# A change to a kernel

A Trainium2 kernel in Tile. Each change is traced through the code before it is run; then its result is given, and at the end why.

## The inputs

From the reference program:

~~~python
D_MODEL = 1024
BATCH = 1
SEQ = 256
DEPTH = 2
CHUNK = 64
MIX_WIDTH = D_MODEL
RWKV_HEADS = 8
RWKV_HEAD_DIM = 64
RWKV_WIDTH = RWKV_HEADS * RWKV_HEAD_DIM
DECAY_LORA = 64
ICL_LORA = 64
GATE_LORA = 128
RWKV_IN = 3 * RWKV_WIDTH + DECAY_LORA + ICL_LORA + GATE_LORA
RET_HEADS = 4
RET_QK_DIM = 64
RET_V_DIM = 128
RET_QK_WIDTH = RET_HEADS * RET_QK_DIM
RET_V_WIDTH = RET_HEADS * RET_V_DIM
RET_IN = 2 * RET_QK_WIDTH + 2 * RET_V_WIDTH
PROJ_WIDTH = RWKV_IN + RET_IN
D_FF = 2816
ROPE_BASE = 10000.0
NORM_EPS = 1e-6
LN_X_EPS = 64e-5
kernel_name = "hybrid_rwkv7_retnet_macaron_trunk"
_drawn_inputs = setup_inputs
def setup_inputs(seed: int = 0) -> dict:
    key = jax.random.key(seed)
    ks = jax.random.split(key, 32)
    f32 = jnp.float32
    def nrm(k, shape, scale):
        return jax.random.normal(k, shape, f32) * scale
    decay_speed = -7.0 + 5.0 * jnp.linspace(0.0, 1.0, RWKV_WIDTH, dtype=f32) ** 0.85 + 0.5
    return {
        "x": nrm(ks[0], (BATCH, SEQ, D_MODEL), 1.0),
        "ffn1_norm": 1.0 + nrm(ks[1], (DEPTH, D_MODEL), 0.1),
        "ffn1_w_gate": nrm(ks[2], (DEPTH, D_MODEL, D_FF), D_MODEL ** -0.5),
        "ffn1_w_up": nrm(ks[3], (DEPTH, D_MODEL, D_FF), D_MODEL ** -0.5),
        "ffn1_w_down": nrm(ks[4], (DEPTH, D_FF, D_MODEL), D_FF ** -0.5),
        "mix_norm": 1.0 + nrm(ks[5], (DEPTH, D_MODEL), 0.1),
        "w_in": nrm(ks[6], (DEPTH, D_MODEL, PROJ_WIDTH), D_MODEL ** -0.5),
        "shift_mu": jax.random.uniform(ks[7], (DEPTH, RWKV_IN), f32),
        "w0": decay_speed[None, :] + nrm(ks[8], (DEPTH, RWKV_WIDTH), 0.1),
        "w_lora_up": nrm(ks[9], (DEPTH, DECAY_LORA, RWKV_WIDTH), 0.1),
        "a0": nrm(ks[10], (DEPTH, RWKV_WIDTH), 0.1),
        "a_lora_up": nrm(ks[11], (DEPTH, ICL_LORA, RWKV_WIDTH), 0.5 * ICL_LORA ** -0.5),
        "g_lora_up": nrm(ks[12], (DEPTH, GATE_LORA, RWKV_WIDTH), GATE_LORA ** -0.5),
        "k_k": 0.85 + nrm(ks[13], (DEPTH, RWKV_WIDTH), 0.05),
        "k_a": 1.0 + nrm(ks[14], (DEPTH, RWKV_WIDTH), 0.05),
        "r_k": nrm(ks[15], (DEPTH, RWKV_HEADS, RWKV_HEAD_DIM), 0.1),
        "ln_x_w": 1.0 + nrm(ks[16], (DEPTH, RWKV_WIDTH), 0.1),
        "ln_x_b": nrm(ks[17], (DEPTH, RWKV_WIDTH), 0.01),
        "w_out": nrm(ks[18], (DEPTH, MIX_WIDTH, D_MODEL), MIX_WIDTH ** -0.5),
        "ffn2_norm": 1.0 + nrm(ks[19], (DEPTH, D_MODEL), 0.1),
        "ffn2_w_gate": nrm(ks[20], (DEPTH, D_MODEL, D_FF), D_MODEL ** -0.5),
        "ffn2_w_up": nrm(ks[21], (DEPTH, D_MODEL, D_FF), D_MODEL ** -0.5),
        "ffn2_w_down": nrm(ks[22], (DEPTH, D_FF, D_MODEL), D_FF ** -0.5),
        "final_norm": 1.0 + nrm(ks[23], (D_MODEL,), 0.1),
    }
def setup_inputs(seed=0):
    import zlib
    import numpy as np
    out = dict(_drawn_inputs(seed))
    spreads = {}
    factors = {'k_k': 3.041, 'ln_x_b': 8.0}
    for name, (base, spread) in spreads.items():
        noise = np.random.default_rng([zlib.crc32(name.encode()), seed]).standard_normal(out[name].shape)
        drawn = base * np.exp(spread * noise) if base else spread * noise
        out[name] = __import__('jax').numpy.asarray(drawn.astype(out[name].dtype))
    for name, factor in factors.items():
        out[name] = (out[name] * factor).astype(out[name].dtype)
    return out
~~~

## The kernel

This version passes the check below. Parts that the changes do not touch are left out, as marked.

~~~python
import math
from contextlib import ExitStack
import numpy as np
import concourse.bass as bass
import concourse.tile as tile
from concourse import mybir
from concourse._compat import with_exitstack
F32 = mybir.dt.float32
F32R = mybir.dt.float32r
BF16 = mybir.dt.bfloat16
AF = mybir.ActivationFunctionType
ALU = mybir.AluOpType
AX = mybir.AxisListType
PSUM = bass.MemoryType.PSUM
D = 1024
S = 256
P = 128
NT = S // P
KD = D // P
DFF = 2816
NB = DFF // 256
# ... lines 22 to 35 stand in the diff
RH = 4
# ... lines 37 to 60 stand in the diff
        elif len(shape) == 4:
            v = v.rearrange("p (a b c) -> p a b c", a=shape[1], b=shape[2])
        return v
class Trunk:
    def __init__(self, ctx, tc, x, w, vecs, lora, fgain, consts, out):
        self.tc, self.nc = tc, tc.nc
        self.x_d, self.w_d, self.out_d = x, w, out
        self.vecs_d, self.lora_d = vecs, lora
        cp = ctx.enter_context(tc.tile_pool(name="const", bufs=1))
# ... lines 70 to 90 stand in the diff
        nc.gpsimd.memset(self.scan[:, ::CH], 0.0)
        self.fg_d = fgain
        self.rings, self.nsmall = {}, C_SCAN + 256
        self.nhalf = self.few(8, "nhalf")
        nc.vector.memset(self.nhalf, -0.5)
        self.ident = self.c[:, C_ID:C_ID + P]
# ... lines 97 to 106 stand in the diff
        if name not in self.rings:
            self.rings[name] = [0, self.nsmall]
            self.nsmall += n * bufs
            assert self.nsmall <= NBASE
        ring = self.rings[name]
        c = ring[1] + n * (ring[0] % bufs)
        ring[0] += 1
        return self.c[:, c:c + n]
    def layer_vecs(self, l):
        nc = self.nc
        self.v = self.few(NVEC, "vec", 2)
        nc.scalar.dma_start(self.v, self.vecs_d[l])
        self.hv = self.few(22, "hvec", 2)
        nc.vector.tensor_scalar(self.hv[:, 0:14], self.v[:, V_MU:V_MU + 14], -1.0, 1.0, op0=ALU.mult, op1=ALU.add)
        nc.vector.tensor_scalar(self.hv[:, 14:22], self.v[:, V_W0:V_W0 + 8], 0.5, None, op0=ALU.mult)
        self.layer = l
# ... lines 123 to 140 stand in the diff
        nc.tensor.matmul(ps, lhsT=ah, rhs=wl, start=False, stop=False)
        nc.tensor.matmul(ps, lhsT=al, rhs=wh, start=False, stop=stop)
    def split(self, hi, lo, src):
        nc = self.nc
        nc.scalar.activation(hi, src, AF.Copy)
        nc.vector.tensor_tensor(lo, src, hi.bitcast(F32), op=ALU.subtract)
    def rms(self, t, name):
        nc = self.nc
        junk = self.A.get([P, D], "junk", BF16)
        ss = self.few(1, "ss", 4)
        nc.scalar.activation(junk, self.x[t], AF.Square, accum_out=ss)
        ms = self.few(1, "ms", 4)
        nc.vector.tensor_scalar(ms, ss, 1.0 / D, EPS, op0=ALU.mult, op1=ALU.add)
# ... lines 154 to 163 stand in the diff
                k = 4 * g + j
                nc.tensor.transpose(ps[:, j, :], self.x[t][:, k * P:(k + 1) * P], self.ident)
# ... lines 166 to 172 stand in the diff
        self.norm_T(t, col)
        xh, xl, R = self.xh[t], self.xl[t], self.R[t]
        hts = []
        def to_features(hh):
            tr = self.ptr.tile([P, 2, P], F32, name="tr")
            for j in range(2):
                nc.tensor.transpose(tr[:, j, :], hh[:, j * P:(j + 1) * P], self.ident)
            ht = self.A.get([P, 2, 2, P], "ht", F32R)
            self.split(ht[:, 0], ht[:, 1], tr)
            hts.append(ht)
        hh = None
        for b in range(NB):
            ps = self.pgu.tile([P, 512], F32, name="gu")
            for k in range(KD):
                wh, wl = self.weights(base + 2 * b + k // 4, 512 * (k % 4), 512)
# ... lines 188 to 199 left out
        acc = [(self.ppr, self.pch)[t].tile([P, 512], F32, name=("pre", "ch")[t]) for _ in range(2)]
        for b in range(NB):
# ... lines 202 to 204 left out
            for m, (j, n) in enumerate(order):
                wh, wl = self.weights(base + 2 * NB + b, 1024 * j + 512 * n, 512)
# ... lines 207 to 218 left out
    def proj_block(self, t, base, blk):
        h0 = 0 if blk == 0 else 1 + 2 * (blk - 1)
        width = 256 if blk == 0 else 512
        per = 2048 // width
        ps = self.pgu.tile([P, 512], F32, name="gu")
        for h in range(KD // per):
            for j in range(per):
                k = per * h + j
                wh, wl = self.weights(base + h0 + h, width * j, width)
                self.mm3(ps[:, :width], self.xh[t][:, k, :], self.xl[t][:, k, :], wh, wl, k == 0, k == KD - 1)
                if width * (j + 1) % 1024 == 0 and k < KD - 1:
                    yield None
        yield ps
    def shifted(self, t, ps, nblk, mu, stream):
        nc, A = self.nc, self.A
        tok = A.get([P, nblk * P], "tok")
        nc.scalar.activation(tok, ps[:, :nblk * P], AF.Copy, scale=self.R[t])
        tr = self.ptr.tile([P, nblk, P], F32, name="tr")
        for j in range(nblk):
            nc.tensor.transpose(tr[:, j, :], tok[:, j * P:(j + 1) * P], self.ident)
        if t == 0:
            last = self.few(nblk, f"last{stream}").unsqueeze(2)
# ... lines 241 to 244 left out
        for j in range(nblk):
            nc.scalar.activation(d[:, j, :], tr[:, j, :], AF.Copy, scale=self.hv[:, mu + j:mu + j + 1])
            nc.vector.scalar_tensor_tensor(d[:, j, 1:], tr[:, j, 0:P - 1], self.v[:, V_MU + mu + j:V_MU + mu + j + 1],
                                           d[:, j, 1:], op0=ALU.mult, op1=ALU.add)
        if t == 1:
            nc.vector.tensor_tensor(d[:, :, 0:1], d[:, :, 0:1], self.last[stream], op=ALU.add)
        return d
    def vb(self, off, n=P):
        return bc(self.v[:, off:off + 4], [P, 4, n])
    def half_sigmoid(self, out, ps, col):
        nc = self.nc
# ... lines 256 to 270 stand in the diff
        nc.vector.tensor_scalar(m0[:, 1, :], m0[:, 1, :], 0.5, 0.5, op0=ALU.mult, op1=ALU.add)
        zw = self.ppr.tile(full, F32, name="pre")
        za = self.ppr.tile(full, F32, name="pre")
        zg = self.ppr.tile(full, F32, name="pre")
        lw, lg = self.lora
        for p in range(NPAIR):
            nc.tensor.matmul(zw[:, p, :], lhsT=lw[0:64, p * P:(p + 1) * P], rhs=m0[0:64, 0, :], start=True, stop=True)
        for p in range(NPAIR):
            nc.tensor.matmul(za[:, p, :], lhsT=lw[64:128, p * P:(p + 1) * P], rhs=m0[64:128, 0, :], start=True, stop=True)
        for p in range(NPAIR):
            nc.tensor.matmul(zg[:, p, :], lhsT=lg[:, p * P:(p + 1) * P], rhs=m0[:, 1, :], start=True, stop=True)
        sw = A.get(full, "sw")
        self.half_sigmoid(sw, zw, 14)
        a = A.get(full, "a")
        self.half_sigmoid(a, za, 18)
        g = A.get(full, "g")
        ACT(g, zg, AF.Copy)
# ... lines 288 to 307 stand in the diff
        sq = A.get(full, "sq")
        ACT(sq, kk, AF.Square)
        ssp = self.ptr.tile([P, 8], F32, name="tr")
        for p in range(NPAIR):
            nc.tensor.matmul(ssp[:, 2 * p:2 * p + 2], lhsT=sq[:, p, :], rhs=self.c[:, C_SEL:C_SEL + 2], start=True, stop=True)
        ssm = self.few(8, "ssm", 4)
        nc.vector.tensor_scalar(ssm, ssp, 1e-24, None, op0=ALU.max)
        rs = self.few(8, "rs", 4)
        nc.gpsimd.tensor_tensor(rs, ssm, self.nhalf, op=ALU.pow)
        ACT(sq.rearrange("p a (b c) -> p (a b) c", b=2), bc(rs, [P, 8, HD]), AF.Copy)
        rb = self.ptr.tile(full, F32, name="tr")
        for p in range(NPAIR):
            nc.tensor.transpose(rb[:, p, :], sq[:, p, :], self.ident)
        TT(kk, kk, rb, op=ALU.mult)
        kh = A.get(full, "kh")
        STT(kh, a, -1.0, self.vb(V_KA), op0=ALU.add, op1=ALU.mult)
        STT(kh, kh, 1.0, k, op0=ALU.add, op1=ALU.mult)
        TT(a, kk, a, op=ALU.mult)
        bk, ar = [], []
        ipv = ip.rearrange("p (a j) b -> p a j b", j=2)
        prv = pr.rearrange("p (a j) b -> p a j b", j=2)
        def ck(v, j):
# ... lines 330 to 383 stand in the diff
        bps = self.ptr.tile(full, F32, name="tr")
        for p in range(NPAIR):
# ... lines 386 to 412 stand in the diff
        full = [P, 4, P]
        n = 16
        d1 = self.dp.tile([64, n * n], F32, name="d1")
        d2 = self.dp.tile([64, n * n], F32, name="d2")
        quads = "(a b) (s i) -> (b s) a i"
        nc.sync.dma_start(d1.rearrange(quads, b=8, s=n), dg.rearrange("q j p i -> q (j p) i"))
# ... lines 419 to 428 left out
        for w in (2, 4, 8):
            sh = [64, w, w, w]
            for step in range(2):
                for b in range(0, n, 2 * w):
# ... lines 433 to 435 left out
                    lo, hi = slice(b, b + w), slice(b + w, b + 2 * w)
                    left = m[:, lo, hi] if step == 0 else xi[:, lo, lo]
                    right = xi[:, hi, hi] if step == 0 else y
                    TT(p3, left.unsqueeze(2).to_broadcast(sh),
                       right.rearrange("u k j -> u j k").unsqueeze(1).to_broadcast(sh), op=ALU.mult)
                for b in range(0, n, 2 * w):
                    o = b // (2 * w) * w ** 3
                    p3 = prod[0:64, o:o + w ** 3].rearrange("u (i j k) -> u i j k", i=w, j=w)
                    y = yi[:, o // w:o // w + w * w].rearrange("u (i j) -> u i j", i=w)
                    nc.vector.tensor_reduce(y if step == 0 else xi[:, b:b + w, b + w:b + 2 * w], p3, axis=AX.X, op=ALU.add)
# ... lines 446 to 451 stand in the diff
        half = [P, NPAIR, HD]
        tt = []
# ... lines 454 to 473 stand in the diff
                for b in range(0, P, 2 * w):
                    c = b % 64
                    nc.vector.tensor_copy(ei[b:b + w, :, b + w:b + 2 * w], els[j][b:b + w, :, c + w:c + 2 * w])
                ps = mm4(ei, tn[j])
# ... lines 478 to 545 stand in the diff
        nc.vector.tensor_reduce(vr, ysq, axis=AX.X, op=ALU.add)
# ... lines 547 to 566 stand in the diff
        qk = A.get([P, 8, HD], "qk")
        nc.scalar.activation(qk, ps.rearrange("p (a b) -> p a b", a=8), AF.Copy, scale=self.R[t])
        cos = self.c[:, C_COS + 32 * t:C_COS + 32 * t + 32].unsqueeze(1).to_broadcast([P, 16, 32])
        sin = self.c[:, C_SIN + 32 * t:C_SIN + 32 * t + 32].unsqueeze(1).to_broadcast([P, 8, 32])
        rot = A.get([P, 8, HD], "rot")
        TT(rot.rearrange("p a (h b) -> p (a h) b", h=2), qk.rearrange("p a (h b) -> p (a h) b", h=2), cos, op=ALU.mult)
        tmp = A.get([P, 8, HD], "rtmp")
        TT(tmp[:, :, 0:32], qk[:, :, 32:64], sin, op=ALU.mult)
        TT(tmp[:, :, 32:64], qk[:, :, 0:32], sin, op=ALU.mult)
        TT(rot[:, :, 0:32], rot[:, :, 0:32], tmp[:, :, 0:32], op=ALU.subtract)
        TT(rot[:, :, 32:64], rot[:, :, 32:64], tmp[:, :, 32:64], op=ALU.add)
        tr = self.ptr.tile([P, 4, P], F32, name="tr")
        rf = rot.rearrange("p a b -> p (a b)")
        for j in range(4):
# ... lines 581 to 586 stand in the diff
        nc.vector.tensor_scalar(hr, self.R[t], 0.5, None, op0=ALU.mult)
        th = A.get([P, 512], "th")
        nc.scalar.activation(th, ps, AF.Tanh, scale=hr)
# ... lines 590 to 597 stand in the diff
        rmask = self.c[:, C_RET:C_RET + 2 * RH * P].rearrange("p (d b m i) -> p d b m i", d=2, b=2, m=2)
        for jt in range(t + 1):
            for par in range(2):
                ps = self.ptr.tile([P, 2, P], F32, name="tr")
                q = slice(64 * par, 64 * par + 64)
                for m in range(2):
                    nc.tensor.matmul(ps[:, m, :], lhsT=self.qkT[jt][q, 2 + m, :],
                                     rhs=self.qkT[t][q, m, :], start=True, stop=True)
                s = A.get([P, 2, P], "sc")
                nc.vector.tensor_tensor(s, ps, rmask[:, t - jt, par], op=ALU.mult)
                sc[jt, par] = s
        o_ps = self.ptr.tile(full, F32, name="tr")
        for h in range(RH):
            for jt in range(t + 1):
                nc.tensor.matmul(o_ps[:, h, :], lhsT=sc[jt, h % 2][:, h // 2, :],
                                 rhs=self.rv[jt][:, h * P:(h + 1) * P], start=jt == 0, stop=jt == t)
        sq = A.get(full, "rsq")
        ss = self.few(RH, "rss", 4)
        for h in range(RH):
            nc.scalar.activation(sq[:, h, :], o_ps[:, h, :], AF.Square, accum_out=ss[:, h:h + 1])
        nc.vector.tensor_scalar(ss, ss, 1.0 / P, EPS, op0=ALU.mult, op1=ALU.add)
# ... lines 619 to 625 stand in the diff
            nc.tensor.transpose(tr[:, j, :], sq[:, j, :], self.ident)
        mh = A.get(full, "rh", F32R)
        ml = A.get(full, "rl", F32R)
        self.split(mh, ml, tr)
        self.mixr[t] = (mh, ml)
# ... lines 631 to 637 stand in the diff
                w = A.get([P, RW], "lora")
                nc.scalar.dma_start(w, self.lora_d[self.layer][:, i * RW:(i + 1) * RW])
                self.lora.append(w)
            self.qkT = {}
            self.rkb = A.get([P, 4, P], "rkb")
# ... lines 643 to 682 stand in the diff
        self.rms(t, 0)
        for n in range(2):
            s = slice(512 * n, 512 * n + 512)
            if len(self.fg) <= n:
                fg = self.A.get([P, 512], "fg")
                nc.scalar.dma_start(fg, self.fg_d[:, s].to_broadcast([P, 512]))
                self.fg.append(fg)
# ... lines 690 to 693 left out
    def stream(self, t, stages):
        for n, (kind, l) in enumerate(stages):
            base = l * PIECES
# ... lines 697 to 711 left out
    def run(self, stages, lag=LAG):
        a, b = self.stream(0, stages), self.stream(1, stages)
        for _ in range(lag):
            next(a)
        live = [a, b]
        while live:
            for s in list(live):
                if next(s, StopIteration) is StopIteration:
                    live.remove(s)
@with_exitstack
def hybrid_trunk(ctx, tc, x, w, vecs, lora, fgain, consts, out, stages=STAGES):
    Trunk(ctx, tc, x, w, vecs, lora, fgain, consts, out).run(stages)
def constants():
    f = np.float32
    c = np.zeros((P, NCONST), f)
# ... lines 727 to 740 stand in the diff
        c[:, C_COS + 32 * t:C_COS + 32 * t + 32] = np.cos(ang)
        c[:, C_SIN + 32 * t:C_SIN + 32 * t + 32] = np.sin(ang)
    lg = np.log(1.0 - 2.0 ** (-5.0 - np.arange(RH)))
    ret = np.zeros((P, 2, 2, 2, P), np.float64)
    j, ii = i[:, None], i[None, :]
    for h in range(RH):
        near = np.where(j // CH == ii // CH, np.exp(lg[h] * np.abs(ii - j)), np.where(j < ii, np.exp(lg[h] * (ii - j)), 0.0))
        ret[:, 0, h % 2, h // 2] = near * HD ** -0.5
# ... lines 749 to 756 left out
def gate_up(g, u):
    both = np.stack([g.reshape(2, 4, P, NB, 256), u.reshape(2, 4, P, NB, 256)], axis=4)
# ... lines 759 to 778 left out
        vecs.append(np.concatenate([cols(v) for v in (
            a["ffn1_norm"][l], a["mix_norm"][l], a["ffn2_norm"][l], mu, a["w0"][l], a["a0"][l], a["k_k"][l],
            a["k_a"][l], a["r_k"][l].reshape(-1), a["ln_x_w"][l], a["ln_x_b"][l])], axis=1))
# ... lines 782 to 785 left out
def launch(arrays, stages):
# ... lines 787 to 789 left out
    feeds, args = {}, []
    for name, v in arrays.items():
        v = np.ascontiguousarray(v)
        feeds[f"in_{name}"] = v
        args.append(nc.dram_tensor(f"in_{name}", v.shape, mybir.dt.from_np(v.dtype), kind="ExternalInput").ap())
    args.append(nc.dram_tensor("out", (NT, P, D), F32, kind="ExternalOutput").ap())
# ... lines 796 to 798 left out
~~~

## The check

Each version is built for the chip and then run in the instruction-level simulator with its race detector on. The run must end, and the outputs must be finite and agree with the reference within bounds. A version can fail by a data race, a semaphore race, a deadlock, NaN or inf, wrong values, a read of memory that it has not written, or a refusal by the build. The simulator fills memory that was never written with NaN and refuses most reads of bytes that still belong to an earlier tile. Tile gives a tile its slot at its first write; tiles of one tag take their slots in the order in which the code first writes them, while other ready work may be reordered; a deadlock over slots is found when the kernel is built.

## Change 1, to the kernel above

~~~diff
--- before.py
+++ after.py
@@ -22,14 +22,15 @@
 DEPTH = 2
 RW = 512
 HD = 64
-NRAW = 4
-NHL = 6
+NRAW = 3
+PB = (3, 3, 2, 2)
+NHL = (5, 4, 5, 6)
+FIRST = 2
 LAG = 2
-CHP = 0
-INVP = 0
-WAIT = (3, 5)
+PLAN = ("mkrqegRvJabcW...w", "mkrqegRvJabcW.....w")
 PAUSE = (1, 1)
 NPAIR = 4
+URGENT = {}
 BUFS = 8
 SIZE = {F32: 4, F32R: 4, BF16: 2}
 CH = 64
@@ -37,24 +38,34 @@
 EPS = 1e-6
 LNX_EPS = 64e-5
 KAPPA = math.exp(-0.5)
+PROJ = {"m": (0, "rwkv_decay"), "k": (1, "rwkv_key"), "r": (2, "rwkv_receptance"), "v": (3, "rwkv_value"),
+        "g": (4, "ret_gate"), "q": (5, "ret_qk"), "e": (6, "ret_value")}
 PIECES = 33 + 13 + 4 + 33
 V_F1, V_MIX, V_F2, V_MU, V_W0, V_A0, V_KK, V_KA, V_RK, V_LW, V_LB = 0, 8, 16, 24, 38, 42, 46, 50, 54, 58, 62
 NVEC = 66
-C_ID, C_MASK, C_ONES, C_CEN, C_SEL, C_COS, C_SIN, C_BLK, C_FOLD, C_RET = 0, 128, 256, 384, 512, 514, 578, 642, 714, 778
+C_ID, C_MASK, C_ONES, C_CEN, C_SEL, C_COS, C_SIN, C_BLK, C_RET = 0, 128, 320, 448, 576, 578, 642, 706, 778
 NCONST = C_RET + 2 * RH * P
 C_SCAN = NCONST
 NBASE = 2560
 STAGES = [(k, l) for l in range(DEPTH) for k in ("f1", "mix", "f2")] + [("out", 0)]
 def bc(ap, shape):
     return ap.unsqueeze(2).to_broadcast(shape)
+def urgent(f):
+    def g(self, t, *args):
+        ahead = URGENT.get(f.__name__, (0, 0))[t]
+        if not ahead:
+            return f(self, t, *args)
+        with self.tc.high_priority(offset=ahead):
+            return f(self, t, *args)
+    return g
 class Tiles:
     def __init__(self, pool):
         self.pool, self.n = pool, 0
-    def get(self, shape, name, dt=F32):
+    def get(self, shape, name, dt=F32, bufs=BUFS):
         self.n += 1
         elems = int(np.prod(shape[1:]))
         size = -(-elems // (2048 // SIZE[dt])) * (2048 // SIZE[dt])
-        t = self.pool.tile([P, size], dt, name=f"{name}_{self.n}", tag=name, bufs=BUFS)
+        t = self.pool.tile([P, size], dt, name=f"{name}_{self.n}", tag=name, bufs=bufs)
         v = t[:, :elems]
         if len(shape) == 3:
             v = v.rearrange("p (a b) -> p a b", a=shape[1])
@@ -70,21 +81,24 @@
         self.cp = cp
         self.sp = ctx.enter_context(tc.tile_pool(name="slots"))
         self.A = Tiles(self.sp)
-        self.rawp = ctx.enter_context(tc.tile_pool(name="raw", bufs=NRAW))
-        self.hlp = ctx.enter_context(tc.tile_pool(name="hl", bufs=NHL))
-        self.xtp = ctx.enter_context(tc.tile_pool(name="xt", bufs=1))
         self.dp = ctx.enter_context(tc.tile_pool(name="dram", bufs=2, space=bass.MemoryType.DRAM))
-        self.pgu = ctx.enter_context(tc.tile_pool(name="pgu", bufs=2, space=PSUM))
-        self.ptr = ctx.enter_context(tc.tile_pool(name="ptr", bufs=2, space=PSUM))
-        self.ppr = ctx.enter_context(tc.tile_pool(name="ppr", bufs=2, space=PSUM))
-        self.pch = ctx.enter_context(tc.tile_pool(name="pch", bufs=2, space=PSUM))
+        self.pgu = ctx.enter_context(tc.tile_pool(name="pgu", bufs=PB[0], space=PSUM))
+        self.ptr = ctx.enter_context(tc.tile_pool(name="ptr", bufs=PB[1], space=PSUM))
+        self.ppr = ctx.enter_context(tc.tile_pool(name="ppr", bufs=PB[2], space=PSUM))
+        self.pch = ctx.enter_context(tc.tile_pool(name="pch", bufs=PB[3], space=PSUM))
         nc = self.nc
-        self.x = []
+        base = cp.tile([P, NBASE + (4 + NRAW) * D], F32, name="base")
+        parts = cp.tile([P, NT, 2, KD, P], F32R, name="parts")
+        self.x, self.xh, self.xl = [], [], []
         for t in range(NT):
-            xt = cp.tile([P, D], F32, name=f"x{t}")
+            xt = base[:, NBASE + t * D:NBASE + t * D + D]
             nc.sync.dma_start(xt, x[t])
             self.x.append(xt)
-        self.c = cp.tile([P, NBASE], F32, name="consts")
+            self.xh.append(parts[:, t, 0])
+            self.xl.append(parts[:, t, 1])
+        self.c = base[:, :NBASE]
+        self.raw = base[:, NBASE + 4 * D:].rearrange("p (n i) -> p n i", n=NRAW)
+        self.nraw = 0
         nc.scalar.dma_start(self.c[:, :NCONST], consts)
         self.scan = self.c[:, C_SCAN:C_SCAN + 256].bitcast(BF16)
         nc.gpsimd.memset(self.scan, 1.0)
@@ -97,10 +111,9 @@
         self.npiece = 0
         self.wq = {}
         self.R = [None, None]
-        self.xh = [None, None]
-        self.xl = [None, None]
         self.fg = []
-        self.ei = [[cp.tile([P, NPAIR, P], F32, name=f"ei{i}{j}") for j in range(2)] for i in range(2)]
+        ei = base[:, NBASE + 2 * D:NBASE + 4 * D].rearrange("p (i j a b) -> p i j a b", i=2, j=2, a=NPAIR)
+        self.ei = [[ei[:, i, j] for j in range(2)] for i in range(2)]
         for x in self.ei[0] + self.ei[1]:
             nc.gpsimd.memset(x, 0.0)
     def few(self, n, name, bufs=1):
@@ -123,18 +136,24 @@
     def half(self, i, h):
         if (i, h) not in self.wq:
             nc = self.nc
-            raw = self.rawp.tile([P, 1024], F32, name="raw")
+            raw = self.raw[:, self.nraw % NRAW]
+            self.nraw += 1
             nc.sync.dma_start(raw, self.w_d[i][:, 1024 * h:1024 * h + 1024])
-            hi = self.hlp.tile([P, 1024], F32R, name="whi")
-            lo = self.hlp.tile([P, 1024], F32R, name="wlo")
-            nc.scalar.activation(hi, raw, AF.Copy)
-            nc.vector.tensor_tensor(lo, raw, hi.bitcast(F32), op=ALU.subtract)
-            self.wq[i, h] = (hi, lo)
+            kind = sum(i % PIECES >= b for b in (33, 33 + FIRST, 46, 50)) % 4
+            parts = []
+            for c in range(2):
+                hi = self.A.get([P, 512], f"whi{kind}", F32R, 2 * NHL[kind])
+                lo = self.A.get([P, 512], f"wlo{kind}", F32R, 2 * NHL[kind])
+                src = raw[:, 512 * c:512 * c + 512]
+                nc.scalar.activation(hi, src, AF.Copy)
+                nc.vector.tensor_tensor(lo, src, hi.bitcast(F32), op=ALU.subtract)
+                parts.append((hi, lo))
+            self.wq[i, h] = parts
         return self.wq[i, h]
     def weights(self, i, col, width):
         h, c = divmod(col, 1024)
-        hi, lo = self.half(i, h)
-        return hi[:, c:c + width], lo[:, c:c + width]
+        hi, lo = self.half(i, h)[c // 512]
+        return hi[:, c % 512:c % 512 + width], lo[:, c % 512:c % 512 + width]
     def mm3(self, ps, ah, al, wh, wl, start, stop):
         nc = self.nc
         nc.tensor.matmul(ps, lhsT=ah, rhs=wh, start=start, stop=False)
@@ -154,10 +173,10 @@
         r = self.few(1, f"R{t}", 2)
         nc.gpsimd.tensor_tensor(r, ms, self.nhalf[:, 0:1], op=ALU.pow)
         self.R[t] = r
+    @urgent
     def norm_T(self, t, col):
         nc = self.nc
-        xh = self.xtp.tile([P, KD, P], F32R, name=f"xh{t}")
-        xl = self.xtp.tile([P, KD, P], F32R, name=f"xl{t}")
+        xh, xl = self.xh[t], self.xl[t]
         for g in range(2):
             ps = self.ptr.tile([P, 4, P], F32, name="tr")
             for j in range(4):
@@ -166,7 +185,6 @@
             xg = self.A.get([P, 4, P], "xg")
             nc.vector.tensor_tensor(xg, ps, bc(self.v[:, col + 4 * g:col + 4 * g + 4], [P, 4, P]), op=ALU.mult)
             self.split(xh[:, 4 * g:4 * g + 4, :], xl[:, 4 * g:4 * g + 4, :], xg)
-        self.xh[t], self.xl[t] = xh, xl
         self.rms(t, col)
     def ffn(self, t, col, base, pause=()):
         nc = self.nc
@@ -256,15 +274,12 @@
         for p in range(NPAIR):
             nc.scalar.activation(out[:, p, :], ps[:, p, :], AF.Tanh, scale=0.5, bias=self.hv[:, col + p:col + p + 1])
         nc.vector.tensor_scalar(out, out, 0.5, 0.5, op0=ALU.mult, op1=ALU.add)
-    def pre_rwkv(self, t, base):
-        nc, A = self.nc, self.A
+    @urgent
+    def rwkv_decay(self, t, ps):
+        nc, A, z = self.nc, self.A, self.z[t]
         TT, ACT, STT = nc.vector.tensor_tensor, nc.scalar.activation, nc.vector.scalar_tensor_tensor
         full = [P, 4, P]
         e, o = slice(0, 64), slice(64, 128)
-        gen = self.proj_block(t, base, 0)
-        for ps in gen:
-            if ps is None:
-                yield
         m0 = self.shifted(t, ps, 2, 0, 0)
         ACT(m0[0:64, 0, :], m0[0:64, 0, :], AF.Tanh)
         ACT(m0[:, 1, :], m0[:, 1, :], AF.Tanh, scale=0.5)
@@ -288,20 +303,21 @@
         cs = A.get([P, 512], "cs")
         nc.vector.tensor_tensor_scan(cs, self.scan, sw.rearrange("p a b -> p (a b)"), 0.0,
                                      op0=ALU.mult, op1=ALU.add)
-        pr = A.get([P, 8, CH + 1], "pr")
-        nc.gpsimd.memset(pr[:, :, 0:1], 1.0)
+        pr = A.get([P, 8, CH], "pr")
         csv = cs.rearrange("p (a b) -> p a b", a=8)
-        ACT(pr[:, :, 1:], csv, AF.Exp, scale=-KAPPA)
+        ACT(pr, csv, AF.Exp, scale=-KAPPA)
         ip = A.get([P, 8, CH], "ip")
         ACT(ip, csv, AF.Exp, scale=KAPPA)
-        pc = self.few(16, f"pc{t}")[0:64].rearrange("p (a b) -> p a b", b=2)
-        for h, q in enumerate((e, o)):
-            ACT(pc[:, :, h], pr[q, :, CH], AF.Copy)
-        yield
-        gen = self.proj_block(t, base, 1)
-        for ps in gen:
-            if ps is None:
-                yield
+        pc = self.few(8, f"pc{t}")
+        ACT(pc, pr[:, :, CH - 1], AF.Copy)
+        z.update(a=a, g=g, pr=pr, ip=ip, pc=pc.rearrange("q (a j) -> q a j", j=2))
+    @urgent
+    def rwkv_key(self, t, ps):
+        nc, A, z = self.nc, self.A, self.z[t]
+        TT, ACT, STT = nc.vector.tensor_tensor, nc.scalar.activation, nc.vector.scalar_tensor_tensor
+        full = [P, 4, P]
+        e, o = slice(0, 64), slice(64, 128)
+        a, pr, ip = z["a"], z["pr"], z["ip"]
         k = self.shifted(t, ps, 4, 2, 1)
         kk = A.get(full, "kk")
         TT(kk, k, self.vb(V_KK), op=ALU.mult)
@@ -330,54 +346,60 @@
             return v.rearrange("p a (j b) -> p a j b", j=2)[:, :, j, :]
         for j in range(2):
             bkj = A.get(full, "bk")
-            TT(bkj[:, :, 0:64], ck(a, j), ipv[:, :, j, :], op=ALU.mult)
-            TT(bkj[:, :, 64:128], ck(kh, j), ipv[:, :, j, :], op=ALU.mult)
+            for q, x in ((e, a), (o, kh), (e, kh), (o, a)):
+                c = 64 if x is kh else 0
+                c = 64 - c if q is e else c
+                TT(bkj[q, :, c:c + 64], ck(x, j)[q], ipv[q, :, j, :], op=ALU.mult)
             bk.append(bkj)
             arj = A.get(full, "ar")
-            STT(arj[:, :, 0:64], ck(kk, j), -1.0, prv[:, :, j, 0:CH], op0=ALU.mult, op1=ALU.mult)
+            c = 64 - 64 * j
+            STT(arj[:, :, c + 1:c + 64], ck(kk, j)[:, :, 1:], -1.0, prv[:, :, j, 0:CH - 1], op0=ALU.mult, op1=ALU.mult)
+            ACT(arj[:, :, c:c + 1], ck(kk, j)[:, :, 0:1], AF.Copy, scale=-1.0)
             ar.append(arj)
-        yield
-        gen = self.proj_block(t, base, 2)
-        for ps in gen:
-            if ps is None:
-                yield
+        z.update(kh=kh, bk=bk, ar=ar, prv=prv, ck=ck)
+    @urgent
+    def rwkv_receptance(self, t, ps):
+        nc, A, z = self.nc, self.A, self.z[t]
+        TT, ACT, STT = nc.vector.tensor_tensor, nc.scalar.activation, nc.vector.scalar_tensor_tensor
+        full = [P, 4, P]
+        e, o = slice(0, 64), slice(64, 128)
+        kh, bk, ar, prv, ck = z["kh"], z["bk"], z["ar"], z["prv"], z["ck"]
         r = self.shifted(t, ps, 4, 6, 2)
         for j in range(2):
-            TT(ar[j][:, :, 64:128], ck(r, j), prv[:, :, j, 1:CH + 1], op=ALU.mult)
-        qp, bkt, els, lws = [], [], [], []
+            TT(ar[j][:, :, 64 * j:64 * j + 64], ck(r, j), prv[:, :, j, :], op=ALU.mult)
+        bkt, els, lbs, kls = [], [], [], []
         misc = A.get([P, 512], "misc")
         dg = misc[:, 0:128].rearrange("q (j p i) -> q j p i", j=2, p=NPAIR)
-        el2 = A.get([P, 2, NPAIR, 64], "el")
-        mask = self.c[:, C_MASK:C_MASK + P].unsqueeze(1).to_broadcast(full)
         for j in range(2):
-            lw2 = []
-            el = el2[:, j]
-            qq = A.get(full, "qp")
-            nc.gpsimd.memset(qq[e, :, 64:128], 0.0)
-            nc.gpsimd.memset(qq[o, :, 0:64], 0.0)
+            m = C_MASK + 64 - 64 * j
+            mask = self.c[0:64, m:m + P].unsqueeze(1).to_broadcast([64, NPAIR, P])
+            gps = []
             for h, q in enumerate((e, o)):
                 gp = self.ptr.tile(full, F32, name="tr")
                 for p in range(NPAIR):
                     nc.tensor.matmul(gp[:, p, :], lhsT=bk[j][q, p, :], rhs=ar[j][q, p, :], start=True, stop=True)
-                lw = A.get(full, "lw")
-                TT(lw, gp, mask, op=ALU.mult)
-                ACT(el[q], lw[e, :, 0:64], AF.Copy)
-                ACT(qq[q, :, 64 * h:64 * h + 64], lw[e, :, 64:128], AF.Copy)
-                ACT(lw[e], ar[j][q], AF.Copy)
-                lw2.append(lw)
-            qp.append(qq)
+                gps.append(gp)
+            lb, kl = A.get(full, "lb"), A.get(full, "kl")
+            TT(lb[o], gps[0][o], mask, op=ALU.mult)
+            TT(lb[e], gps[1][e], mask, op=ALU.mult)
+            TT(kl[e], gps[0][e], mask, op=ALU.mult)
+            TT(kl[o], gps[1][o], mask, op=ALU.mult)
+            lbs.append(lb)
+            kls.append(kl)
+            el = lb[:, :, 64 - 64 * j:128 - 64 * j]
             els.append(el)
-            lws.append(lw2)
             ld = A.get([P, NPAIR, 4, 16], "ld")
             TT(ld, el.rearrange("q p (b i) -> q p b i", b=4),
                self.c[:, C_BLK + 8:C_BLK + 72].rearrange("q (b i) -> q b i", b=4).unsqueeze(1).to_broadcast([P, NPAIR, 4, 16]),
                op=ALU.mult)
             nc.vector.tensor_reduce(dg[:, j], ld.rearrange("q p b i -> q p i b"), axis=AX.X, op=ALU.add)
+            bs = A.get(full, "bs")
+            TT(bs, bk[j], bc(z["pc"][:, :, j], full), op=ALU.mult)
             tr = self.ptr.tile(full, F32, name="tr")
             for p in range(NPAIR):
-                nc.tensor.transpose(tr[:, p, :], bk[j][:, p, :], self.ident)
-            bt = A.get([P, NPAIR, 2, HD], "bkt")
-            ACT(bt, tr.rearrange("q p (h d) -> q p h d", h=2), AF.Copy)
+                nc.tensor.transpose(tr[:, p, :], bs[:, p, :], self.ident)
+            bt = A.get([P, NPAIR, P], "bkt")
+            ACT(bt, tr, AF.Copy)
             bkt.append(bt)
         bn = A.get(full, "bn")
         TT(bn, r, kh, op=ALU.mult)
@@ -386,27 +408,31 @@
             nc.tensor.matmul(bps[:, p, :], lhsT=self.rkb[:, p, :], rhs=bn[:, p, :], start=True, stop=True)
         bo = A.get(full, "bo")
         ACT(bo, bps, AF.Copy)
-        if INVP:
-            with self.tc.high_priority(offset=INVP):
-                tts = self.inverse(t, els, dg, misc)
-        else:
-            tts = self.inverse(t, els, dg, misc)
-        yield
-        gen = self.proj_block(t, base, 3)
-        for ps in gen:
-            if ps is None:
-                yield
+        xc = self.inverse(t, els, dg, misc)
+        z.update(lbs=lbs, kls=kls, bkt=bkt, els=els, bo=bo, xc=xc)
+    @urgent
+    def rwkv_value(self, t, ps):
+        nc, A, z = self.nc, self.A, self.z[t]
+        TT, ACT = nc.vector.tensor_tensor, nc.scalar.activation
+        g, bo = z["g"], z["bo"]
+        full = [P, 4, P]
         v = self.shifted(t, ps, 4, 10, 3)
         tr = self.ptr.tile(full, F32, name="tr")
         for p in range(NPAIR):
             nc.tensor.matmul(tr[:, p, :], lhsT=v[:, p, :], rhs=self.c[:, C_CEN:C_CEN + P], start=True, stop=True)
-        vt = A.get([P, NPAIR, 2, HD], "vt")
-        ACT(vt, tr.rearrange("q p (h d) -> q p h d", h=2), AF.Copy)
+        uvs = []
+        for j in range(2):
+            uv = A.get([P, NPAIR, 2, HD], "uv")
+            for h, q in enumerate((slice(0, 64), slice(64, 128))):
+                nc.gpsimd.memset(uv[q, :, 1 - h, :], 0.0)
+                ACT(uv[q, :, h, :], tr[64 * j:64 * j + 64, :, 64 * h:64 * h + 64], AF.Copy)
+            uvs.append(uv)
         TT(v, bo, v, op=ALU.mult)
         TT(v, v, self.vb(V_LB), op=ALU.add)
         TT(v, v, g, op=ALU.mult)
         TT(g, g, self.vb(V_LW), op=ALU.mult)
-        self.pre[t] = (lws, qp, tts, bkt, vt, v, g, pc)
+        z.update(uvs=uvs, v=v)
+    @urgent
     def inverse(self, t, els, dg, misc):
         nc, A = self.nc, self.A
         TT, ACT = nc.vector.tensor_tensor, nc.scalar.activation
@@ -446,6 +472,13 @@
         nc.sync.dma_start(d2, xi.rearrange("u s i -> u (s i)"))
         xc = misc[:, 128:256].rearrange("q (j p i) -> q j p i", j=2, p=NPAIR)
         nc.sync.dma_start(xc.rearrange("q j p i -> q (j p) i"), d2.rearrange(quads, b=8, s=n))
+        return xc
+    @urgent
+    def merge(self, t):
+        nc, A, n = self.nc, self.A, 16
+        els, xc = self.z[t]["els"], self.z[t]["xc"]
+        TT, ACT = nc.vector.tensor_tensor, nc.scalar.activation
+        full = [P, 4, P]
         sel = self.c[:, C_SEL:C_SEL + 2].unsqueeze(1).unsqueeze(3).to_broadcast([P, NPAIR, 2, HD])
         near = self.c[:, C_BLK + 8:C_BLK + 72:16].unsqueeze(1).unsqueeze(3).to_broadcast([P, NPAIR, 4, n])
         every = self.c[:, C_BLK:C_BLK + 8].unsqueeze(1).unsqueeze(3).to_broadcast([P, NPAIR, 8, n])
@@ -454,20 +487,21 @@
         def mm4(lhs, rhs):
             ps = self.ppr.tile(half, F32, name="pre")
             for p in range(NPAIR):
-                nc.tensor.matmul(ps[:, p, :], lhsT=lhs[:, p, :], rhs=rhs if rhs.shape[1] == HD else rhs[:, p, :],
-                                 start=True, stop=True)
+                nc.tensor.matmul(ps[:, p, :], lhsT=lhs[:, p, :], rhs=rhs[:, p, :], start=True, stop=True)
             return ps
+        def turn(out, x):
+            nc.vector.transpose(out.rearrange("q p j -> q (p j)"), x.rearrange("q p j -> q (p j)"))
         tc, tn = [], []
         for j in range(2):
             tt.append(A.get(full, "tt"))
             TT(tt[j].rearrange("q p (b i) -> q p b i", b=8), xc[:, j].unsqueeze(2).to_broadcast([P, NPAIR, 8, n]),
                every, op=ALU.mult)
-            tc.append(A.get(half, "tc"))
+            both = A.get([P, 2, NPAIR, HD], "tc")
+            tc.append(both[:, 0])
+            tn.append(both[:, 1])
             TT(tc[j].rearrange("q p (b i) -> q p b i", b=4), xc[:, j].unsqueeze(2).to_broadcast([P, NPAIR, 4, n]),
                near, op=ALU.mult)
-        for j in range(2):
-            tn.append(A.get(half, "tn"))
-            ACT(tn[j], mm4(tt[j], self.c[:, C_FOLD:C_FOLD + HD]), AF.Copy)
+            turn(tn[j], tc[j])
         for i, w in enumerate((16, 32)):
             for j in range(2):
                 ei = self.ei[i][j]
@@ -478,68 +512,73 @@
                 x1 = A.get([P, NPAIR, 2, HD], "x1")
                 TT(x1, ps.unsqueeze(2).to_broadcast([P, NPAIR, 2, HD]), sel, op=ALU.mult)
                 x1 = x1.rearrange("q p h d -> q p (h d)")
-                if i == 0:
-                    x1c = A.get(half, "x1c")
-                    ACT(x1c, ps, AF.Copy)
-                    ps = mm4(tt[j], x1c)
-                    TT(tn[j], ps, tn[j], op=ALU.add)
                 ps = mm4(x1, tc[j])
                 if i == 0:
                     TT(tc[j], ps, tc[j], op=ALU.add)
+                    turn(tn[j], tc[j])
                 else:
                     for r in (0, 64):
                         q = slice(r, r + 64)
                         TT(tt[j][q, :, q], ps[q], tc[j][q], op=ALU.add)
-        return tt
-    def chain(self, t):
-        nc, A = self.nc, self.A
+        self.z[t]["tts"] = tt
+    @urgent
+    def chain(self, t, j):
+        nc, A, z = self.nc, self.A, self.z[t]
+        assert self.nchunk == 2 * t + j
+        self.nchunk += 1
         TT, ACT = nc.vector.tensor_tensor, nc.scalar.activation
-        full, pvd = [P, 4, P], [P, NPAIR, 2, HD]
+        pvd, half = [P, NPAIR, 2, HD], [P, NPAIR, HD]
         e, o = slice(0, 64), slice(64, 128)
-        lws, qp, tts, bkt, vt, bo, g, pc = self.pre[t]
-        y = A.get([P, 2, NPAIR, HD], "y")
-        for j in range(2):
-            c = 2 * t + j
-            src = slice(64 * j, 64 * j + 64)
-            if c == 0:
-                sv = A.get(pvd, "sv")
-                nc.gpsimd.memset(sv[e], 0.0)
-                self.sv = sv
-            sv = self.sv
-            uv = A.get(pvd, "uv")
-            for dst in (sv, uv):
-                ACT(dst[o], vt[src], AF.Copy)
-            wy = self.pch.tile(pvd, F32, name="ch")
+        lb, kl, tt, bt, uv, ar = (z[n][j] for n in ("lbs", "kls", "tts", "bkt", "uvs", "ar"))
+        if j == 0:
+            z["y"] = A.get(pvd, "y")
+        y = z["y"]
+        c = 2 * t + j
+        at, rt = slice(64 - 64 * j, 128 - 64 * j), slice(64 * j, 64 * j + 64)
+        wy = self.pch.tile(pvd, F32, name="ch")
+        for p in range(NPAIR):
+            nc.tensor.matmul(wy[:, p], lhsT=kl[:, p, :], rhs=uv[:, p], start=p == 0, stop=c == 0 and p == NPAIR - 1)
+        if c > 0:
             for p in range(NPAIR):
-                for h in range(2):
-                    nc.tensor.matmul(wy[:, p, h, :], lhsT=lws[j][h][:, p, :], rhs=sv[:, p, h, :], start=True, stop=True)
-            wt = A.get([P, NPAIR, HD], "wt")
-            ACT(wt[e], wy[e, :, 0, :], AF.Copy)
-            ACT(wt[o], wy[e, :, 1, :], AF.Copy)
-            yp = A.get([P, NPAIR, HD], "yp")
-            ACT(yp[e], wy[o, :, 0, :], AF.Copy)
-            ACT(yp[o], wy[o, :, 1, :], AF.Copy)
-            u = self.pch.tile([P, NPAIR, HD], F32, name="ch")
-            for p in range(NPAIR):
-                nc.tensor.matmul(u[:, p, :], lhsT=tts[j][:, p, :], rhs=wt[:, p, :], start=True, stop=True)
-            ACT(uv[e, :, 0, :], u[e], AF.Copy)
-            ACT(uv[e, :, 1, :], u[o], AF.Copy)
-            ACT(wt, u, AF.Copy)
+                nc.tensor.matmul(wy[:, p], lhsT=ar[:, p, :], rhs=self.sv[:, p], start=False, stop=p == NPAIR - 1)
+            if c < 3:
+                kept = A.get(pvd, "kept")
+                for h, q in enumerate((e, o)):
+                    TT(kept[q, :, h, :], self.sv[q, :, h, :], bc(z["pc"][q, :, j], [64, NPAIR, HD]), op=ALU.mult)
+        wt = A.get(half, "wt")
+        ACT(wt[e], wy[at, :, 1, :], AF.Copy)
+        nc.vector.tensor_copy(wt[o], wy[at, :, 0, :])
+        u = self.pch.tile(half, F32, name="ch")
+        for p in range(NPAIR):
+            nc.tensor.matmul(u[:, p, :], lhsT=tt[:, p, :], rhs=wt[:, p, :], start=True, stop=True)
+        ACT(uv[e, :, 1, :], u[e], AF.Copy)
+        nc.vector.tensor_copy(uv[o, :, 0, :], u[o])
+        if c < 3:
             sn = self.pch.tile(pvd, F32, name="ch")
             for p in range(NPAIR):
-                nc.tensor.matmul(sn[:, p, :, :], lhsT=bkt[j][:, p, :, :], rhs=uv[:, p, :, :], start=True, stop=True)
-            if c < 3:
-                nsv = A.get(pvd, "sv")
-                for h, q in enumerate((e, o)):
-                    TT(nsv[e, :, h, :], sn[q, :, h, :], sv[e, :, h, :], op=ALU.add)
-                pcb = pc.rearrange("q (a j) h -> q a j h", j=2)[:, :, j, :]
-                TT(nsv[e], nsv[e], pcb.unsqueeze(3).to_broadcast([64, NPAIR, 2, HD]), op=ALU.mult)
-                self.sv = nsv
-            yq = self.pch.tile([P, NPAIR, HD], F32, name="ch")
-            for p in range(NPAIR):
-                nc.tensor.matmul(yq[:, p, :], lhsT=qp[j][:, p, :], rhs=wt[:, p, :], start=True, stop=True)
-            TT(y[:, j], yq, yp, op=ALU.add)
-        yf = y.rearrange("q j p d -> q (j p) d")
+                nc.tensor.matmul(sn[:, p], lhsT=bt[:, p, :], rhs=uv[:, p], start=True, stop=True)
+            nsv = A.get(pvd, "sv")
+            for h, q in enumerate((e, o)):
+                nc.gpsimd.memset(nsv[q, :, 1 - h, :], 0.0)
+                if c == 0:
+                    nc.vector.tensor_copy(nsv[q, :, h, :], sn[q, :, h, :])
+                else:
+                    TT(nsv[q, :, h, :], sn[q, :, h, :], kept[q, :, h, :], op=ALU.add)
+            self.sv = nsv
+        ACT(y[rt], wy[rt], AF.Copy)
+        yq = self.pch.tile(half, F32, name="ch")
+        for p in range(NPAIR):
+            for h, q in enumerate((o, e)):
+                nc.tensor.matmul(yq[q, p, :], lhsT=lb[q, p, rt], rhs=uv[q, p, h, :], start=True, stop=True)
+        for h, q in enumerate((o, e)):
+            TT(y[rt, :, h, :], yq[q], y[rt, :, h, :], op=ALU.add)
+    @urgent
+    def chain_out(self, t):
+        nc, A, z = self.nc, self.A, self.z[t]
+        TT, ACT = nc.vector.tensor_tensor, nc.scalar.activation
+        full = [P, 4, P]
+        y, bo, g = z["y"], z["v"], z["g"]
+        yf = y.rearrange("q p h d -> q (p h) d")
         ysq = A.get([P, 8, HD], "ysq")
         ACT(ysq, yf, AF.Square)
         vr = self.few(8, "yvar", 4)
@@ -547,20 +586,18 @@
         nc.vector.tensor_scalar(vr, vr, 1.0 / HD, LNX_EPS, op0=ALU.mult, op1=ALU.add)
         rv = self.few(8, "yrs", 4)
         nc.gpsimd.tensor_tensor(rv, vr, self.nhalf, op=ALU.pow)
-        yn = A.get(pvd, "yn")
-        for j in range(2):
-            dst = slice(64 * j, 64 * j + 64)
-            for h, q in enumerate((e, o)):
-                TT(yn[dst, :, h, :], y[q, j], bc(rv[q, 4 * j:4 * j + 4], [64, NPAIR, HD]), op=ALU.mult)
+        yn = A.get([P, 8, HD], "yn")
+        TT(yn, yf, bc(rv, [P, 8, HD]), op=ALU.mult)
         tr = self.pch.tile(full, F32, name="ch")
         for p in range(NPAIR):
-            nc.tensor.transpose(tr[:, p, :], yn[:, p].rearrange("q h d -> q (h d)"), self.ident)
+            nc.tensor.transpose(tr[:, p, :], yn[:, 2 * p:2 * p + 2].rearrange("q h d -> q (h d)"), self.ident)
         TT(g, tr, g, op=ALU.mult)
         TT(g, g, bo, op=ALU.add)
         mh = A.get(full, "mh", F32R)
         ml = A.get(full, "ml", F32R)
         self.split(mh, ml, g)
         self.mixw[t] = (mh, ml)
+    @urgent
     def ret_qk(self, t, ps):
         nc, A = self.nc, self.A
         TT = nc.vector.tensor_tensor
@@ -581,6 +618,7 @@
             nc.tensor.transpose(tr[:, j, :], rf[:, j * P:(j + 1) * P], self.ident)
         self.qkT[t] = A.get([P, 4, P], "qkT")
         nc.scalar.activation(self.qkT[t], tr, AF.Copy)
+    @urgent
     def ret_gate(self, t, ps):
         nc, A = self.nc, self.A
         hr = self.few(1, "hr", 4)
@@ -590,8 +628,14 @@
         gg = A.get([P, 512], "gg")
         nc.scalar.activation(gg, ps, AF.Copy, scale=hr)
         nc.vector.scalar_tensor_tensor(th, th, 1.0, gg, op0=ALU.add, op1=ALU.mult)
-        return th
-    def ret_core(self, t, th):
+        self.th[t] = th
+    @urgent
+    def ret_value(self, t, ps):
+        rv = self.A.get([P, 512], "rv")
+        self.nc.scalar.activation(rv, ps, AF.Copy, scale=self.R[t])
+        self.rv[t] = rv
+    @urgent
+    def ret_core(self, t):
         nc, A = self.nc, self.A
         full = [P, 4, P]
         sc = {}
@@ -619,7 +663,7 @@
         rr = self.few(RH, "rrs", 4)
         nc.gpsimd.tensor_tensor(rr, ss, self.nhalf[:, 0:RH], op=ALU.pow)
         for h in range(RH):
-            nc.vector.scalar_tensor_tensor(sq[:, h, :], o_ps[:, h, :], rr[:, h:h + 1], th[:, h * P:(h + 1) * P],
+            nc.vector.scalar_tensor_tensor(sq[:, h, :], o_ps[:, h, :], rr[:, h:h + 1], self.th[t][:, h * P:(h + 1) * P],
                                            op0=ALU.mult, op1=ALU.mult)
         tr = self.ptr.tile(full, F32, name="tr")
         for j in range(RH):
@@ -631,7 +675,7 @@
     def mix(self, t, base):
         nc, A = self.nc, self.A
         if t == 0:
-            self.last, self.pre = {}, {}
+            self.nchunk, self.last, self.z, self.th = 0, {}, [{}, {}], {}
             self.mixw, self.mixr, self.rv = {}, {}, {}
             self.lora = []
             for i in range(2):
@@ -643,40 +687,36 @@
             nc.vector.tensor_tensor(self.rkb, self.c[:, C_ONES:C_ONES + P].unsqueeze(1).to_broadcast([P, 4, P]),
                                     self.vb(V_RK), op=ALU.mult)
         self.norm_T(t, V_MIX)
-        yield from self.pre_rwkv(t, base)
-        if CHP:
-            with self.tc.high_priority(offset=CHP):
-                self.chain(t)
-        else:
-            self.chain(t)
-        for blk in (4, 5, 6):
-            for ps in self.proj_block(t, base, blk):
-                if ps is None:
-                    yield
-            if blk == 4:
-                th = self.ret_gate(t, ps)
-            elif blk == 5:
-                self.ret_qk(t, ps)
+        for step in PLAN[t]:
+            if step in PROJ:
+                blk, then = PROJ[step]
+                for ps in self.proj_block(t, base, blk):
+                    if ps is None:
+                        yield
+                getattr(self, then)(t, ps)
+                yield
+            elif step == ".":
+                yield
+            elif step == "J":
+                self.merge(t)
+            elif step in "ab":
+                self.chain(t, "ab".index(step))
+            elif step == "c":
+                self.chain_out(t)
+            elif step == "R":
+                self.ret_core(t)
             else:
-                rv = A.get([P, 512], "rv")
-                nc.scalar.activation(rv, ps, AF.Copy, scale=self.R[t])
-                self.rv[t] = rv
-                self.ret_core(t, th)
-            yield
-        for half in range(2):
-            mh, ml = (self.mixr, self.mixw)[half][t]
-            for n in range(2):
-                ps = self.pgu.tile([P, 512], F32, name="gu")
-                for k in range(4):
-                    wh, wl = self.weights(base + 13 + 2 * half + n, 512 * k, 512)
-                    self.mm3(ps, mh[:, k, :], ml[:, k, :], wh, wl, k == 0, k == 3)
-                    if k == 1:
-                        yield
-                s = slice(512 * n, 512 * n + 512)
-                nc.vector.tensor_tensor(self.x[t][:, s], ps, self.x[t][:, s], op=ALU.add)
-                yield
-            if half == 0:
-                for _ in range(WAIT[t]):
+                half = "Ww".index(step)
+                mh, ml = (self.mixr, self.mixw)[half][t]
+                for n in range(2):
+                    ps = self.pgu.tile([P, 512], F32, name="gu")
+                    for k in range(4):
+                        wh, wl = self.weights(base + 13 + 2 * half + n, 512 * k, 512)
+                        self.mm3(ps, mh[:, k, :], ml[:, k, :], wh, wl, k == 0, k == 3)
+                        if k == 1:
+                            yield
+                    s = slice(512 * n, 512 * n + 512)
+                    nc.vector.tensor_tensor(self.x[t][:, s], ps, self.x[t][:, s], op=ALU.add)
                     yield
     def final(self, t):
         nc = self.nc
@@ -727,14 +767,14 @@
     i = np.arange(P)
     c[:, C_ID:C_ID + P] = np.eye(P, dtype=f)
     r, q = i[:, None] % 64, i[None, :] % 64
-    c[:, C_MASK:C_MASK + P] = np.where(i[None, :] < 64, r < q, r <= q)
+    for n in range(3):
+        c[:, C_MASK + 64 * n:C_MASK + 64 * n + 64] = (r <= q if n == 1 else r < q)[:, :64]
     same = (i[:, None] // 64) == (i[None, :] // 64)
     c[:, C_ONES:C_ONES + P] = same
     c[:, C_CEN:C_CEN + P] = np.eye(P) - same / 64.0
     c[:, C_SEL:C_SEL + 2] = (i[:, None] // 64) == np.arange(2)[None, :]
     c[:, C_BLK:C_BLK + 8] = (i[:, None] // 16) == np.arange(8)[None, :]
     c[:, C_BLK + 8:C_BLK + 72] = (i[:, None] // 16 % 4) == (np.arange(64)[None, :] // 16)
-    c[:, C_FOLD:C_FOLD + 64] = r == np.arange(64)[None, :]
     inv = (f(1.0) / (f(10000.0) ** np.linspace(0.0, 1.0, 32, dtype=f))).astype(f)
     for t in range(NT):
         ang = ((i + P * t).astype(f)[:, None] * inv[None, :]).astype(f)
~~~

### Trace

1. The hunks in order.
- Constants: `NRAW` 4→3, new `PB = (3, 3, 2, 2)`, `NHL` becomes a tuple, `PLAN`, `URGENT = {}`.
- `PROJ` table; `C_MASK` widens to 192 columns, `C_FOLD` goes; `urgent` wrapper; `Tiles.get` takes `bufs`.
- `__init__`: pools `raw`, `hl`, `xt` removed; PSUM pools `pgu`, `ptr`, `ppr`, `pch` take `bufs=PB[i]`; x, constants, ei and raw become views of one tile `base`; `parts` holds xh/xl.
- `ei` becomes views of `base`.
- `half`/`weights`: raw is a manual ring of 3; hi/lo become 512-wide tiles with tags `whi{kind}`, `wlo{kind}`.
- `norm_T` (two hunks): uses the fixed xh/xl views.
- `pre_rwkv` splits into `rwkv_decay`, `rwkv_key`, `rwkv_receptance`, `rwkv_value`; `pr` loses its leading column; `pc` is [128, 8]; new layouts of `bk`, `ar`; new `lb`, `kl`, `bs`, `uv`.
- `inverse` returns `xc`; `merge` uses `nc.vector.transpose`.
- `chain(t, j)` per chunk, `wy` accumulates in a `pch` tile; `chain_out`.
- `ret_gate`, `ret_value`, `ret_core` pass data through `self.th`, `self.rv`.
- `mix` follows `PLAN`; `constants` builds three mask blocks.

2. PSUM pools: do they fit? Before the change each of the four pools had `bufs=2`: 2+2+2+2 = 8 banks. The Trainium skill, "PSUM — Partial Sum Buffer", gives 8 banks of 2 KiB per partition, so the passing version sat exactly at the limit. Each pool uses one tag: `name="gu"`, `"tr"`, `"pre"`, `"ch"`. Each tag has full-bank tiles: `[P, 512]` F32 in `pgu`, `full = [P, 4, P]` F32 in `ptr` and `ppr`, `pvd` in `pch`, each 2048 bytes per partition; Tile pads PSUM slots to a bank in any case. After the change: pgu 3 × 2048 = 6144, ptr 3 × 2048 = 6144, ppr 4096, pch 4096, total 20480 bytes against 16384: 10 banks asked, 8 present. All four pools are entered with `ctx.enter_context` in `__init__` and stay open together. If `bufs` is a reservation, the kernel lacks two banks.

3. Is `bufs` a reservation in this kernel? The passing code is tested for this. `self.sp = tc.tile_pool(name="slots")` has no `bufs`, and `Tiles.get` passed `bufs=BUFS` (8) with each tile padded to a multiple of 2048 bytes and `tag=name`. The printed passing lines name well over forty tags (`junk`, `xg`, `ht`, `tok`, `sw`, `a`, `g`, `cs`, `pr`, `ip`, `kk`, `sq`, `kh`, `bk`, `ar`, `misc`, `lw`, `qp`, ... `fg`). Forty tags × 8 × 2 KiB = 640 KiB per partition, far over 224 KiB. That version builds, so for those tiles `bufs` acts as a cap on live tiles drawn from free space, not as a reservation. The lines that build the `TileContext` (796 to 798) are left out. Step 2 therefore needs a correction: 10 is a sum of caps, and whether PSUM pools with pool-level `bufs` also draw on demand is not printed. The change's own SBUF numbers point the same way: `2 * NHL` tiles of 2 KiB for hi and lo sum to 2 × 2 × 20 × 2 KiB = 160 KiB, plus `base` 9728 × 4 = 38912 bytes and `parts` 16 KiB, which only works as caps. The no-space finding is thus possible, not certain.

4. If slots are taken on demand, can PSUM deadlock? Largest simultaneous holds: `zw, za, zg` are three `pre` tiles against a cap of 2; `zw` is released after `half_sigmoid(sw, ...)`, which needs only `zw`. In `rwkv_receptance`, `gps` holds two `tr` tiles while the projection `ps` has been read by `shifted`. In `chain`, `wy` is read last by `ACT(y[rt], wy[rt])`, which depends only on `wy`; `u` is freed after the two copies into `uv`; `sn` then takes the second slot. `yq` needs `wy` or `sn` freed, and both readers are independent of `yq`. No cycle appears from these lines.

5. The accumulation in `wy`. `start=p == 0` clears the bits of the bank once; p = 1..3 write disjoint 128-column slices with clear bits and overwrite; for c > 0 the `ar` matmuls add. That is the one-`first_mm` idiom of the PSUM page. However `lhsT=kl[:, p, :]` and `rhs=uv[:, p]` read all of `uv`. In `rwkv_value`, for h=0, q=e: `memset(uv[e, :, 1, :])`, write `uv[e, :, 0, :]`; for h=1 mirror. All of `uv` is written before `chain`. `self.sv` is written fully: memset of the off-half and copy or add of the on-half. `kept` is read only on the halves written, for c = 1, 2. These close.

6. Two-input VectorE ops. `TT(lb[o], gps[0][o], mask)`: one PSUM input, one SBUF input at partition 0, so the rule on two SBUF inputs does not bite. `TT(y[rt, :, h, :], yq[q], y[rt, :, h, :])` likewise has one PSUM input. `TT(bkj[q], ck(x, j)[q], ipv[q])` starts both SBUF inputs at the same partition. Legal.

7. The `yq` matmuls. For h=0, q=o: `lhsT=lb[64:128, p, rt]`, `rhs=uv[64:128, p, 0, :]`, output `yq[64:128, p, :]`; for h=1, q=e: rows 0..63, output partitions 0..63. These are different row tiles writing one bank, alternating eight times with no wait between them on TensorE. The outputs lie in different quadrants (2-3 against 0-1), and the PSUM page measures the collision per bank × quadrant, though the tiling guide it quotes says different row tiles may not use the same bank at once. A bank conflict report is possible here. The `gp` matmuls avoid this with one tile per row tile.

8. The raw ring. `self.raw[:, self.nraw % 3]` rotates views of `base`; trips 0, 1, 2 use slots 0, 1, 2, trip 3 reuses slot 0 after both `activation` and `tensor_tensor` reads of trip 0, which Tile tracks on the tile. `base` layout: constants 0..2560, x 2560..4608, ei 4608..6656, raw 6656..9728, disjoint. Constants: `C_BLK + 72 = 778 = C_RET`, `NCONST = 1802`, rings start at 2058; `pc` shrinks from 16 to 8 columns each.

9. Order of streams. `assert self.nchunk == 2 * t + j`: with `LAG = 2`, t=0 runs `J a b c` with no yield between, two steps ahead, before t=1 reaches `a`. `ret_core(1)` needs `qkT[0]`, `rv[0]`, set earlier. Weight tiles shared by both streams need at most about three halves live against caps of 8 to 12 tiles. These hold.

10. Forecast. The data paths traced in steps 5, 6, 8 and 9 show no unwritten read. The first fault that could be met is at build: PSUM pools printed with `bufs` summing to 10 banks against 8, where the passing version used exactly 8. Step 3 shows caps acting on demand for SBUF tiles, which weakens this but does not close it for pool-level PSUM `bufs`. Next in rank is the `yq` row-tile bank sharing (a race), then wrong values in the reworked chunk algebra. On the printed lines the overcommitted PSUM comes first, and a refusal by the build is forecast.

Verdict before the run: the build refuses it (chance of passing: 35 in 100).

### Result

The version passed the check.

## Why change 1 passed

A near version failed with a data race:

~~~text
PsumBankConflict: PSUM bank conflict (core 0): PE WRITE(ch_3101) and the earlier PE WRITE(ch_3101) both use PSUM bank 6, partitions 0-31, and nothing orders them: the earlier instruction is PE instruction #1437 and engine PE is only synchronized with PE instructions through #1424. PSUM collision: two Tensor Engine matmuls from different row tiles (stationary operands at SBUF partitions 64 and 0, tiling mode 64x64) write the same PSUM bank quadrant (partitions 0-63 and 0-63) without ordering. The PE array runs different row tiles of one tiling mode concurrently; on trn2 this is NRT error 1004 (PSUM_COLLISION) at 4 or more fp32 columns per matmul and silently wrong sums at 1-2 columns.
[cut]
~~~

From that version to this one:

~~~diff
--- before.py
+++ after.py
@@ -567,9 +567,10 @@
             self.sv = nsv
         ACT(y[rt], wy[rt], AF.Copy)
-        yq = self.pch.tile(pvd, F32, name="ch")
+        yq = self.pch.tile(half, F32, name="ch")
         for p in range(NPAIR):
             for h, q in enumerate((o, e)):
-                nc.tensor.matmul(yq[rt, p, h, :], lhsT=lb[q, p, rt], rhs=uv[q, p, h, :], start=True, stop=True)
-        TT(y[rt], yq[rt], y[rt], op=ALU.add)
+                nc.tensor.matmul(yq[q, p, :], lhsT=lb[q, p, rt], rhs=uv[q, p, h, :], start=True, stop=True)
+        for h, q in enumerate((o, e)):
+            TT(y[rt, :, h, :], yq[q], y[rt, :, h, :], op=ALU.add)
     @urgent
     def chain_out(self, t):
~~~

The tightest place is the `yq` matmuls in `chain`. They alternate `lhsT=lb[q, p, rt]` between `q = o` (SBUF partition 64) and `q = e` (partition 0), two row tiles writing one `ch` bank.

The near version wrote both into `yq[rt, p, h, :]`: the same partitions, different columns. Its message names two PE writes to `ch_3101`, stationary operands at partitions 64 and 0, outputs "partitions 0-63 and 0-63". That is this pair at `j = 0`, where `rt` is 0:64: the other printed matmuls into `ch` tiles take stationary operands over all 128 partitions.

This version writes `yq[q, p, :]`, so the row tile at 64 owns partitions 64-127 (quadrants 2-3) and the one at 0 owns quadrants 0-1. The message gives the deciding rule: different row tiles of one tiling mode must not write the same bank quadrant unordered. The Trainium skill, "PSUM — Partial Sum Buffer", measures collisions per bank × quadrant too, but also quotes the vendor guide that different row tiles cannot use one bank at once. That is stricter than the message, and the chip case is not run.

`PB = (3, 3, 2, 2)` sums to 10 against 8 banks, yet the build accepted it, so these `bufs` act as caps on live slots, not reservations.

The trace in hindsight. Step 10 went wrong: "the overcommitted PSUM comes first, and a refusal by the build is forecast." It assumed, unchecked, that pool-level `bufs` on a PSUM pool reserves banks. Step 3 had already shown from printed code that for the tiles of the `slots` pool in this kernel `bufs` does not reserve: 40 tags × 8 × 2 KiB = 640 KiB builds in the passing kernel. Step 4 found no slot cycle. Nothing printed set PSUM pools apart, so a possible fault was ranked as met.

Step 3's "only works as caps" is loose: 160 + 38 + 16 = 214 KiB is under 224 KiB, and exceeds the limit only with the other tags or the 16 KiB scratch.

Step 7 read the disjoint quadrants of `yq[q, p, :]` correctly but left the conflict "possible"; that slice is what closes it for the checker.

Step 9's "at most about three halves" overlooks the two extra dots before `w` in the plan for t=1. They widen a lag of 2 to 4, so all four `w` halves (8 `whi3` tiles) can be live before t=1 reads one. That is still under the cap of 12, so the step's conclusion stands.

To carry over. When a change raises pool `bufs` past the 8 PSUM banks, test against the passing kernel's own tag totals whether `bufs` reserves or caps, then count live tiles. When unordered matmuls of one tiling mode with stationary operands at partitions 0 and 64 write one PSUM bank, check that their outputs lie in different quadrants.
